# A change to a kernel

A Trainium2 kernel in raw Bass. Each change is traced through the code before it is run; then its result is given, and at the end why.

## The inputs

From the reference program:

~~~python
D_MODEL = 1024
BATCH = 1
SEQ = 256
DEPTH = 1
HEAD_DIM = 64
D_MIX = D_MODEL
MOBA_HEADS = 8
MOBA_BLOCK = 256
MOBA_TOPK = 3
DIFF_HEADS = 4
DIFF_V_DIM = 2 * HEAD_DIM
Q_BLOCK = 128
MOBA_W = MOBA_HEADS * HEAD_DIM
DIFF_QK_W = DIFF_HEADS * 2 * HEAD_DIM
DIFF_V_W = DIFF_HEADS * DIFF_V_DIM
PROJ_COLS = 3 * MOBA_W + 2 * DIFF_QK_W + DIFF_V_W
SPLITS = (MOBA_W, 2 * MOBA_W, 3 * MOBA_W, 3 * MOBA_W + DIFF_QK_W, 3 * MOBA_W + 2 * DIFF_QK_W)
PEER_HEADS = 8
PEER_N_KEYS = 128
PEER_N_EXPERTS = PEER_N_KEYS * PEER_N_KEYS
PEER_D_QUERY = 256
PEER_D_HALF = PEER_D_QUERY // 2
PEER_TOPK = 16
PEER_CHUNK = 128
RMS_EPS = 1e-6
kernel_name = 'hybrid_moba_diffattn_peer_layer'
_drawn_inputs = setup_inputs
def setup_inputs(seed: int = 0) -> dict:
    key = jax.random.key(seed)
    ks = jax.random.split(key, 13)
    f32 = jnp.float32
    def nrm(k, shape, scale):
        return jax.random.normal(k, shape, f32) * scale
    def gain(k, shape):
        return 1.0 + 0.02 * jax.random.normal(k, shape, f32)
    return {
        'x': nrm(ks[0], (BATCH, SEQ, D_MODEL), 1.0),
        'norm1_g': gain(ks[1], (DEPTH, D_MODEL)),
        'w_in': nrm(ks[2], (DEPTH, D_MODEL, PROJ_COLS), D_MODEL ** -0.5),
        'moba_qk_norm_g': gain(ks[3], (DEPTH, 2, HEAD_DIM)),
        'diff_qk_norm_g': gain(ks[4], (DEPTH, 2, HEAD_DIM)),
        'diff_lambda': nrm(ks[5], (DEPTH, 4, HEAD_DIM), 0.1),
        'diff_subln_g': gain(ks[6], (DEPTH, DIFF_V_DIM)),
        'w_out': nrm(ks[7], (DEPTH, D_MIX, D_MODEL), D_MIX ** -0.5),
        'norm2_g': gain(ks[8], (DEPTH, D_MODEL)),
        'peer_w_query': nrm(ks[9], (DEPTH, D_MODEL, PEER_HEADS * PEER_D_QUERY), D_MODEL ** -0.5),
        'peer_sub_keys': nrm(ks[10], (DEPTH, PEER_HEADS, 2, PEER_N_KEYS, PEER_D_HALF), PEER_D_HALF ** -0.5),
        'peer_u': nrm(ks[11], (DEPTH, PEER_N_EXPERTS, D_MODEL), D_MODEL ** -0.5),
        'peer_v': nrm(ks[12], (DEPTH, PEER_N_EXPERTS, D_MODEL), 0.3),
    }
def setup_inputs(seed=0):
    import zlib
    import numpy as np
    out = dict(_drawn_inputs(seed))
    spreads = {}
    factors = {'moba_qk_norm_g': 5.768, 'diff_qk_norm_g': 3.136, 'diff_subln_g': 3.366, 'norm2_g': 3.195}
    for name, (base, spread) in spreads.items():
        noise = np.random.default_rng([zlib.crc32(name.encode()), seed]).standard_normal(out[name].shape)
        drawn = base * np.exp(spread * noise) if base else spread * noise
        out[name] = __import__('jax').numpy.asarray(drawn.astype(out[name].dtype))
    for name, factor in factors.items():
        out[name] = (out[name] * factor).astype(out[name].dtype)
    return out
~~~

## The kernel

This version passes the check below. Parts that the changes do not touch are left out, as marked.

~~~python
import math
from contextlib import ExitStack
import concourse.bass as bass
from concourse import mybir
# ... lines 5 to 10 stand in the diff
P = 128
SEQ = 256
D = 1024
HALVES = SEQ // P
KD = D // P
HEAD = 64
MOBA_HEADS = 8
DIFF_HEADS = 4
COLS = 512
TOPK = 16
PEER_HEADS = 8
N_KEYS = 128
SLOTS = PEER_HEADS * TOPK
HP = PEER_HEADS * 2
TILES = N_KEYS
EPS = 1e-6
LAM_INIT = 0.8 - 0.6 * math.exp(-0.3 * 0)
# ... lines 28 to 34 stand in the diff
MOBA_N = MOBA_HEADS
INSTANCES = MOBA_HEADS + 2 * DIFF_HEADS
MIXES = MOBA_HEADS + DIFF_HEADS
TOK_STEP = 8
G1, G2, GQK, GSUB = 0, 8, 16, 20
N_GAINS = 21
def layer(nc, x, norm1_g, w_in, moba_g, diff_g, diff_lambda, subln_g, w_out, norm2_g, w_query, sub_keys,
          peer_u, peer_v, out):
    keep = ExitStack()
    base = (nc.sbuf_base + 31) // 32 * 32
    class Region:
        def __init__(self, at):
# ... lines 47 to 53 stand in the diff
            return t
# ... lines 55 to 61 stand in the diff
    u_raw = whole.put("u_raw", [P, 2, D])
# ... lines 63 to 80 stand in the diff
    skT = over.put("skT", [P, HP, N_KEYS])
    routing_at = over.at
    bias_t = over.put("bias_t", [P, MOBA_HEADS, 3 * P])
    v_sb = over.put("v_sb", [P, 2, HALVES, COLS])
    x_sb = over.put("x_sb", [P, HALVES, D])
    scaled = over.put("scaled", [P, HALVES, D])
# ... lines 87 to 95 left out
    assert over.at <= arena_at + 4 * SEQ * N_KEYS
    over = Region(stream_at)
    qkT = over.put("qkT", [P, 4, 4, SEQ])
    sk_nat = over.put("sk_nat", [P, HP, P])
    normed = over.put("normed", [P, 2, COLS])
    squares = over.put("squares", [P, 2, COLS])
    logits = over.put("logits", [P, 2, 3 * P])
# ... lines 103 to 126 stand in the diff
        x_loaded = [sem(f"x_loaded{h}") for h in range(HALVES)]
        gains_loaded = sem("gains_loaded")
        lam_loaded = sem("lam_loaded")
        sk_loaded = sem("sk_loaded")
# ... lines 131 to 136 stand in the diff
        bias_ready = sem("bias_ready")
        iota_ready = sem("iota_ready")
        dve_step = sem("dve_step")
# ... lines 140 to 145 left out
        feat_done = sem("feat_done")
# ... lines 147 to 166 left out
        edots_ready = sem("edots_ready")
# ... lines 168 to 174 left out
        xn_lo_done = sem("xn_lo_done")
        query_done = sem("query_done")
        query_ready = sem("query_ready")
        scores_done = sem("scores_done")
        scores_ready = sem("scores_ready")
# ... lines 180 to 185 stand in the diff
        ut_done = sem("ut_done")
        ut_hi_done = sem("ut_hi_done")
        ut_lo_done = sem("ut_lo_done")
        h_done = sem("h_done")
        gelu_done = sem("gelu_done")
        act_done = sem("act_done")
        act_hi_done = sem("act_hi_done")
        act_lo_done = sem("act_lo_done")
# ... lines 194 to 197 left out
        def need(eng, s, value):
            if not isinstance(value, int) or value > 0:
                eng.wait_ge(s, value)
# ... lines 201 to 217 left out
        def _(sp):
# ... lines 219 to 230 left out
            for w in range(1, 12):
                if w >= W_SLOTS:
                    sp.wait_ge(w_used, w - W_SLOTS + 1)
                sp.dma_start(w_ring[:, w % W_SLOTS, :, :], w_source(w)).then_inc(w_loaded[w % W_SLOTS], 16)
                if w == 3:
                    sp.dma_start(sk_nat[:, :, :], sub_keys[0].rearrange("h a n d -> n (h a) d")).then_inc(sk_loaded, 16)
            def load_u(t, p, held=True):
                if held:
                    sp.wait_ge(ut_done, 2 * t - 2)
                sp.dma_start(u_raw[:, p, :], peer_u[0, bass.ds(t * P, P), :]).then_inc(u_loaded[p], 16)
            def load_v(t, p, held=True):
# ... lines 242 to 265 stand in the diff
                sp.dma_start(out[0, h * P:(h + 1) * P, :], gate_m[:, 8 * h:8 * h + 8, :].rearrange("p a b -> p (a b)"))\
                  .then_inc(stored, 16)
            sp.wait_ge(stored, 16 * HALVES)
        @block.gpsimd
        def _(pool):
            pool.memset(ident[:, :], 0.0).then_inc(pool_step, 1)
# ... lines 272 to 279 stand in the diff
            pool.iota(dist[:, P:3 * P], pattern=[[1, 2 * P]], base=-P, channel_multiplier=-1,
                      allow_small_or_imprecise_dtypes=True).then_inc(pool_step, 1)
            pool.wait_ge(pool_step, 3)
            for h in range(MOBA_HEADS - 1, -1, -1):
                if h == 0:
                    pool.wait_ge(pool_step, 3 + MOBA_HEADS - 1)
                pool.tensor_scalar(bias_t[:, h, :], dist[:, :], 2.0 ** -(h + 1), None, ALU.mult).then_inc(pool_step, 1)
            pool.wait_ge(pool_step, 3 + MOBA_HEADS)
            pool.affine_select(out=bias_t[:, :, 0:P], in_=bias_t[:, :, 0:P], compare_op=ALU.is_ge, fill=MASKED,
                               base=0, pattern=[[0, MOBA_HEADS], [-1, P]], channel_multiplier=1)\
                .then_inc(bias_ready, 1)
# ... lines 291 to 296 stand in the diff
                act.wait_ge(x_loaded[h], 16)
                act.activation(scaled[:, h, :], x_sb[:, h, :], ACT.Square, accum_out=tiny["ssq"][:, h:h + 1])\
                   .then_inc(ssq_done, 1)
            act.wait_ge(gainsT_done, 1)
            act.activation(gains[:, :], ps[5][:, 0:N_GAINS], ACT.Copy).then_inc(gains_ready, 1)
# ... lines 302 to 304 left out
            act.activation(gains[:, GQK:GQK + 3:2], gains[:, GQK:GQK + 3:2], ACT.Copy, scale=HEAD ** -0.5)\
# ... lines 306 to 386 left out
            def scores_evac(hp):
                act.wait_ge(scores_done, hp + 1)
                act.activation(scores[:, :, hp, :], ps[hp % 2][:, 0:SEQ].rearrange("p (h n) -> p h n", h=2), ACT.Copy)\
                   .then_inc(scores_ready, 1)
            for hp in range(HP):
                act.wait_ge(query_done, hp + 1)
                if hp >= 2:
                    act.wait_ge(scores_done, hp - 1)
                act.activation(qT[:, hp % 2, :], ps[2 + hp % 2][:, 0:SEQ], ACT.Copy).then_inc(query_ready, 1)
# ... lines 396 to 409 stand in the diff
                    if b == 0:
# ... lines 411 to 443 stand in the diff
                   .then_inc(y_ready, 1)
        @block.vector
        def _(dve):
            steps = [0]
            def mark(ins):
                steps[0] += 1
                ins.then_inc(dve_step, 1)
                return steps[0]
            def link(ins):
                dve.wait_ge(dve_step, mark(ins))
            dve.wait_ge(ssq_done, 2)
            dve.tensor_scalar(tiny["ms"][:, :], tiny["ssq"][:, :], 1.0 / D, EPS, ALU.mult, ALU.add).then_inc(ms_ready, 1)
# ... lines 456 to 466 left out
            for g in range(QK_GROUPS):
                cols = slice(8 * g, 8 * g + 8)
# ... lines 469 to 495 left out
            def mix_diff(i):
# ... lines 497 to 510 left out
                for h, lo, hi in ((0, 0, P), (1, P, 3 * P)):
                    at = mark(dve.tensor_scalar(expd[:, (n + 1) % 4, lo:hi], expd[:, (n + 1) % 4, lo:hi],
                                                tiny["rlam"][:, 2 * i + h:2 * i + h + 1], None, ALU.mult))
                dve.wait_ge(dve_step, at)
                for h, lo, hi in ((0, 0, P), (1, P, 3 * P)):
                    c = h * INSTANCES + n
                    ins = dve.scalar_tensor_tensor(mixed[:, i % 2, lo:hi], expd[:, n % 4, lo:hi], tiny["rsum"][:, c:c + 1],
# ... lines 518 to 527 left out
            for h in range(HALVES):
                c = h * INSTANCES
                at = mark(dve.reciprocal(tiny["rsum"][:, c:c + MOBA_HEADS], tiny["sums"][:, c:c + MOBA_HEADS]))
# ... lines 531 to 537 left out
            for h in range(HALVES):
                dve.wait_ge(d_sq_done, h + 1)
                at = mark(dve.tensor_reduce(tiny["d_ss"][:, 4 * h:4 * h + 4],
# ... lines 541 to 545 left out
            for h in range(HALVES):
                dve.tensor_tensor(scaled[:, h, COLS:D].rearrange("p (h d) -> p h d", d=P),
                                  ps[6 + h][:, :].rearrange("p (h d) -> p h d", d=P),
                                  tiny["d_rs"][:, 4 * h:4 * h + 4].unsqueeze(2).to_broadcast([P, DIFF_HEADS, P]),
                                  ALU.mult).then_inc(mix_ready, 1)
            dve.wait_ge(ssq_done, 2 + 4)
            link(dve.tensor_reduce(tiny["ssq2s"][:, :], tiny["ssq2"][:, :].rearrange("p (h c) -> p h c", c=2), AX.X, ALU.add))
            dve.tensor_scalar(tiny["ms2"][:, :], tiny["ssq2s"][:, :], 1.0 / D, EPS, ALU.mult, ALU.add).then_inc(ms_ready, 1)
            dve.wait_ge(sd_ready, 2)
            link(dve.reciprocal(tiny["rstd2"][:, :], tiny["sd2"][:, :]))
            for h in range(HALVES):
                for c in range(2):
                    ins = dve.tensor_scalar(scaled[:, h, c * COLS:(c + 1) * COLS], ps[4 + 2 * h + c][:, :],
                                            tiny["rstd2"][:, h:h + 1], None, ALU.mult)
                    ins.then_inc(scaled_ready, 1)
            for pair in range(4):
# ... lines 562 to 672 stand in the diff
                   .then_inc(y_ready, 1)
        @block.tensor
        def _(pe):
            mm = pe.matmul
            pe.wait_ge(ident_ready, 1)
            pe.wait_ge(gains_loaded, 16 * 7)
            pe.transpose(ps[5][:, 0:N_GAINS], gain_rows[:, :], ident[0:N_GAINS, 0:N_GAINS]).then_inc(gainsT_done, 1)
# ... lines 680 to 790 left out
            for hp in range(HP):
# ... lines 792 to 794 left out
                if hp >= 2:
                    pe.wait_ge(query_ready, hp - 1)
                for k in range(KD):
                    ins = mm(ps[2 + hp % 2][:, 0:SEQ], w_ring[:, w % W_SLOTS, k, c * P:(c + 1) * P], featT[:, k, :],
                             start=k == 0, stop=k == KD - 1)
                ins.then_inc(query_done, 1)
                if c == 3:
                    pe.wait_ge(query_done, hp + 1)
                    pe.sem_inc(w_used, 1)
# ... lines 804 to 845 stand in the diff
                for h in range(HALVES):
                    for a, b in ((act_hi, v_hi), (act_hi, v_lo), (act_lo, v_hi)):
                        for c in range(2):
# ... lines 849 to 880 stand in the diff
    import numpy as _np
# ... lines 882 to 886 left out
    for name in _INS:
        a = _np.ascontiguousarray(inputs[name])
        arrays[f"in_{name}_dram"] = a
        args.append(nc.dram_tensor(f"in_{name}_dram", a.shape, _mybir.dt.from_np(a.dtype), kind="ExternalInput").ap())
    args.append(nc.dram_tensor("out_0_dram", (1, SEQ, D), _mybir.dt.float32, kind="ExternalOutput").ap())
# ... lines 892 to 894 left out
~~~

## The check

Each version is built for the chip and then run in the instruction-level simulator with its race detector on. The run must end, and the outputs must be finite and agree with the reference within bounds. A version can fail by a data race, a semaphore race, a deadlock, NaN or inf, wrong values, a read of memory that it has not written, or a refusal by the build. The simulator fills memory that was never written with NaN and refuses most reads of bytes that still belong to an earlier tile. The race detector takes semaphore waits and drains, with what follows from them, as order. Queue order serves between TensorE's matmuls and transposes, except in the row-tile case below; on another engine it does not order a compute instruction's write after an earlier compute instruction's read, whatever the distance. It also counts as data races, when nothing orders them, two engines on one PSUM bank and 32-partition quadrant, reads included; two matmuls from different row tiles of one tiling mode into one bank and quadrant; and two Pool instructions in which different Q7 cores both read or both write the same 16 partitions, the cores being counted from each operand's start partition. A wait on an engine's compute instruction covers its earlier compute instructions. Most reads of SBUF or PSUM bytes last written under another tensor's name are refused, padding included.

## Change 1, to the kernel above

~~~diff
--- before.py
+++ after.py
@@ -5,6 +5,7 @@
 F32 = mybir.dt.float32
 F32R = mybir.dt.float32r
 U32 = mybir.dt.uint32
+BF16 = mybir.dt.bfloat16
 ALU = mybir.AluOpType
 ACT = mybir.ActivationFunctionType
 AX = mybir.AxisListType
@@ -28,7 +29,10 @@
 MASKED = -1.0e30
 REMOVED = -3.0e38
 W_SLOTS = 4
-LAG = 8
+TAIL_TILES = 10
+GATE_TILES = 16
+LAG = TAIL_TILES + GATE_TILES
+CAND_ROWS = 17
 BLOCK_ORDER = [0, 1, 3, 4, 2, 5]
 QK_GROUPS = 4 * HALVES
 GROUPS = 6 * HALVES
@@ -47,7 +51,7 @@
             self.at = at
         def put(self, name, shape, dt=F32):
             t = nc.alloc_sbuf_tensor_at(name, shape, dt, offset=self.at)
-            size = 4
+            size = 2 if dt == BF16 else 4
             for n in shape[1:]:
                 size *= n
             self.at += (size + 31) // 32 * 32
@@ -55,7 +59,7 @@
     whole = Region(base)
     ident = whole.put("ident", [P, P])
     gains = whole.put("gains", [P, N_GAINS])
-    routes = whole.put("routes", [P, 3, SEQ])
+    routes = whole.put("routes", [P, 5, SEQ], BF16)
     xn_hi = whole.put("xn_hi", [P, KD, SEQ], F32R)
     xn_lo = whole.put("xn_lo", [P, KD, SEQ], F32R)
     stream_at = whole.at
@@ -63,18 +67,24 @@
     v_raw = whole.put("v_raw", [P, 2, D])
     ut_hi = whole.put("ut_hi", [P, 2, KD, P], F32R)
     ut_lo = whole.put("ut_lo", [P, 2, KD, P], F32R)
-    h_ring = whole.put("h_ring", [P, LAG, SEQ])
+    h_out = whole.put("h_out", [P, 2, SEQ])
+    h_in = whole.put("h_in", [P, 2, SEQ])
+    split_at = whole.at
     act_hi = whole.put("act_hi", [P, 2, SEQ], F32R)
     act_lo = whole.put("act_lo", [P, 2, SEQ], F32R)
-    split_at = whole.at
     v_hi = whole.put("v_hi", [P, 2, D], F32R)
     v_lo = whole.put("v_lo", [P, 2, D], F32R)
+    whole.at += 2048
     arena_at = whole.at
     gate_m = whole.put("gate_m", [P, SEQ, N_KEYS])
     over = Region(split_at)
-    hot1 = over.put("hot1", [P, TOK_STEP, N_KEYS])
-    hot2 = over.put("hot2", [P, TOK_STEP, N_KEYS])
-    iota_row = over.put("iota_row", [P, P])
+    hot2 = over.put("hot2", [P, 2, N_KEYS, TOK_STEP], BF16)
+    hot1 = over.put("hot1", [P, 2, N_KEYS, TOK_STEP], BF16)
+    gated1 = over.put("gated1", [P, 2, 3, N_KEYS, TOK_STEP], BF16)
+    key_no = over.put("key_no", [P, N_KEYS, TOK_STEP], BF16)
+    assert over.at <= arena_at
+    over = Region(split_at)
+    qT = over.put("qT", [P, 2, SEQ])
     over = Region(arena_at)
     w_ring = over.put("w_ring", [P, W_SLOTS, KD, COLS])
     featT = over.put("featT", [P, KD, SEQ])
@@ -103,24 +113,25 @@
     expd = over.put("expd", [P, 4, 3 * P])
     mixed = over.put("mixed", [P, 2, 3 * P])
     probsT = over.put("probsT", [P, 2, 3 * P])
-    assert over.at <= split_at + 16384 - 512
-    over = Region(stream_at)
-    qT = over.put("qT", [P, 2, SEQ])
+    assert over.at <= arena_at - 2048 - 2048
     over = Region(routing_at)
     scores = over.put("scores", [P, HALVES, HP, N_KEYS])
-    key_val = over.put("key_val", [P, HP, TOPK])
-    key_idx = over.put("key_idx", [P, HP, TOPK], U32)
-    key_idf = over.put("key_idf", [P, HP, TOPK])
-    cand = over.put("cand", [P, PEER_HEADS, TOPK, TOPK])
-    match = over.put("match", [P, PEER_HEADS, TOPK, TOPK])
-    best = over.put("best", [P, PEER_HEADS, TOPK])
-    pos = over.put("pos", [P, PEER_HEADS, TOPK], U32)
+    key_val = over.put("key_val", [P, HALVES, HP, TOPK])
+    key_idx = over.put("key_idx", [P, HALVES, HP, TOPK], U32)
+    key_idb = over.put("key_idb", [P, HALVES, HP, TOPK], BF16)
+    cand = over.put("cand", [P, PEER_HEADS, CAND_ROWS * 8])
+    match = over.put("match", [P, PEER_HEADS, TOPK, TOPK], BF16)
+    iota16 = over.put("iota16", [P, TOPK], BF16)
+    best = over.put("best", [P, HALVES, PEER_HEADS, TOPK])
+    pos = over.put("pos", [P, SLOTS], U32)
     pos_u = over.put("pos_u", [P, 2, SLOTS], U32)
-    pos_f = over.put("pos_f", [P, 2, SLOTS])
-    chosen = over.put("chosen", [P, 3, SLOTS])
+    pos_b = over.put("pos_b", [P, 3, SLOTS], BF16)
+    chosen = over.put("chosen", [P, HALVES, 3, SLOTS])
     gsum = over.put("gsum", [P, 2, PEER_HEADS])
+    rest = over.put("rest", [P, 2, P])
     assert over.at <= arena_at + 4 * SEQ * N_KEYS
     with keep:
+        h_spill = nc.dram_tensor("h_spill", (TILES, P, SEQ), F32, kind="Internal").ap()
         ps = [keep.enter_context(nc.psum_tensor(f"bank{i}", [P, COLS], F32)) for i in range(8)]
         def sem(name):
             return keep.enter_context(nc.semaphore(name))
@@ -131,6 +142,8 @@
         w_loaded = [sem(f"w_loaded{i}") for i in range(W_SLOTS)]
         u_loaded = [sem(f"u_loaded{i}") for i in range(2)]
         v_loaded = [sem(f"v_loaded{i}") for i in range(2)]
+        h_stored = [sem(f"h_stored{i}") for i in range(2)]
+        h_loaded = [sem(f"h_loaded{i}") for i in range(2)]
         stored = sem("stored")
         ident_ready = sem("ident_ready")
         pool_step = sem("pool_step")
@@ -180,6 +193,9 @@
         chosen_ready = sem("chosen_ready")
         routesT_done = sem("routesT_done")
         routes_ready = sem("routes_ready")
+        hot1_ready = sem("hot1_ready")
+        gexp_in = sem("gexp_in")
+        gexp_done = sem("gexp_done")
         hot_ready = sem("hot_ready")
         gate_done = sem("gate_done")
         gate_ready = sem("gate_ready")
@@ -242,24 +258,47 @@
                 if held:
                     sp.wait_ge(v_lo_done, t - 1)
                 sp.dma_start(v_raw[:, p, :], peer_v[0, bass.ds(t * P, P), :]).then_inc(v_loaded[p], 16)
-            sp.wait_ge(scores_done, HP)
-            for t in range(2):
-                load_u(t, t, False)
+            def store_h(t, p):
+                sp.wait_ge(gelu_done, t + 1)
+                sp.dma_start(h_spill[bass.ds(t, 1), :, :].rearrange("a p c -> (a p) c"), h_out[:, p, :])\
+                  .then_inc(h_stored[p], 16)
+            def load_h(t, p, held=True):
+                if held:
+                    sp.wait_ge(act_lo_done, t - 1)
+                sp.wait_ge(h_stored[p], (t - p) * 8 + 16)
+                sp.dma_start(h_in[:, p, :], h_spill[bass.ds(t, 1), :, :].rearrange("a p c -> (a p) c"))\
+                  .then_inc(h_loaded[p], 16)
+            sp.wait_ge(feat_done, 8)
+            load_u(0, 0, False)
+            load_u(1, 1, False)
+            load_v(0, 0, False)
+            load_v(1, 1, False)
+            load_u(2, 0)
+            load_u(3, 1)
+            store_h(0, 0)
+            store_h(1, 1)
             with sp.Fori(0, (LAG - 2) // 2) as turn:
-                t = turn * 2 + 2
+                t = turn * 2 + 4
                 for p in range(2):
                     load_u(t + p, p)
+                    store_h(t + (p - 2), p)
             for p in range(2):
-                load_v(p, p, False)
-                load_u(LAG + p, p)
-            with sp.Fori(0, (TILES - (LAG + 2)) // 2) as turn:
+                load_h(p, p, False)
+            with sp.Fori(0, (TILES - LAG - 2) // 2) as turn:
                 t = turn * 2 + (LAG + 2)
                 for p in range(2):
                     load_u(t + p, p)
+                    store_h(t + (p - 2), p)
+                    load_h(t + (p - LAG), p)
                     load_v(t + (p - LAG), p)
-            with sp.Fori(0, LAG // 2) as turn:
-                t = turn * 2 + (TILES - LAG)
-                for p in range(2):
+            for t in range(TILES, TILES + 2):
+                store_h(t - 2, t % 2)
+                load_h(t - LAG, t % 2)
+                load_v(t - LAG, t % 2)
+            with sp.Fori(0, (LAG - 2) // 2) as turn:
+                t = turn * 2 + (TILES + 2 - LAG)
+                for p in range(2):
+                    load_h(t + p, p)
                     load_v(t + p, p)
             sp.wait_ge(y_ready, 4)
             for h in range(HALVES):
@@ -272,8 +311,6 @@
             pool.wait_ge(pool_step, 1)
             pool.affine_select(out=ident[:, :], in_=ident[:, :], compare_op=ALU.not_equal, fill=1.0, base=0,
                                pattern=[[-1, P]], channel_multiplier=1).then_inc(ident_ready, 1)
-            pool.iota(iota_row[:, :], pattern=[[1, P]], base=0, channel_multiplier=0,
-                      allow_small_or_imprecise_dtypes=True).then_inc(iota_ready, 1)
             dist = bias_t[:, 0, :]
             pool.iota(dist[:, 0:P], pattern=[[1, P]], base=0, channel_multiplier=-1,
                       allow_small_or_imprecise_dtypes=True).then_inc(pool_step, 1)
@@ -291,6 +328,11 @@
             pool.affine_select(out=bias_t[:, :, P:3 * P], in_=bias_t[:, :, P:3 * P], compare_op=ALU.is_ge, fill=MASKED,
                                base=P, pattern=[[0, MOBA_HEADS], [-1, 2 * P]], channel_multiplier=1)\
                 .then_inc(bias_ready, 1)
+            pool.wait_ge(feat_done, 12)
+            pool.iota(iota16[:, :], pattern=[[1, TOPK]], base=0, channel_multiplier=0,
+                      allow_small_or_imprecise_dtypes=True).then_inc(iota_ready, 1)
+            pool.iota(key_no[:, :, :], pattern=[[1, N_KEYS], [0, TOK_STEP]], base=0, channel_multiplier=0,
+                      allow_small_or_imprecise_dtypes=True).then_inc(iota_ready, 1)
         @block.scalar
         def _(act):
             for h in range(HALVES):
@@ -396,14 +438,6 @@
                 if hp >= 1:
                     scores_evac(hp - 1)
             scores_evac(HP - 1)
-            for h in range(HALVES):
-                act.wait_ge(edots_ready, 2 * h + 2)
-                act.activation(best[:, :, :], best[:, :, :], ACT.Exp).then_inc(edots_ready, 1)
-            with act.Fori(0, SEQ // TOK_STEP) as i:
-                for b in range(2):
-                    act.wait_ge(gate_done, 2 * i + (b + 1))
-                    act.activation(gate_m[:, bass.ds(i * TOK_STEP + 4 * b, 4), :].rearrange("p a b -> p (a b)"),
-                                   ps[b][:, :], ACT.Copy).then_inc(gate_ready, 1)
             def ut_split(t, p):
                 for b in range(2):
                     need(act, ut_done, 2 * t + (b + 1))
@@ -411,33 +445,54 @@
                         need(act, h_done, t - 1)
                     act.activation(ut_hi[:, p, 4 * b:4 * b + 4, :].rearrange("p a b -> p (a b)"), ps[b][:, :], ACT.Copy)\
                        .then_inc(ut_hi_done, 1)
-            def v_split(t, slot):
-                p = slot % 2
+            def gelu(t, p, bank):
+                need(act, h_done, t + 1)
+                need(act, h_stored[p], (t - p) * 8)
+                act.activation(h_out[:, p, :], ps[bank][:, 0:SEQ], ACT.Gelu).then_inc(gelu_done, 1)
+            def v_split(t, p):
                 need(act, act_done, t + 1)
                 need(act, v_used, t - 1)
-                act.activation(act_hi[:, p, :], h_ring[:, slot, :], ACT.Copy).then_inc(act_hi_done, 1)
+                act.activation(act_hi[:, p, :], h_in[:, p, :], ACT.Copy).then_inc(act_hi_done, 1)
                 need(act, v_loaded[p], (t - p) * 8 + 16)
                 act.activation(v_hi[:, p, :], v_raw[:, p, :], ACT.Copy).then_inc(v_hi_done, 1)
-            def gelu(t, slot):
-                need(act, h_done, t + 1)
-                need(act, act_lo_done, t - (LAG - 1))
-                act.activation(h_ring[:, slot, :], ps[2 + slot % 2][:, 0:SEQ], ACT.Gelu).then_inc(gelu_done, 1)
-            def act_step(s, j, splits_u=True, splits_v=True, gelus=True):
-                if splits_u:
-                    ut_split(s + 1, (j + 1) % 2)
-                if splits_v:
-                    v_split(s - (LAG - 1), (j + 1) % LAG)
-                if gelus:
-                    gelu(s, j % LAG)
             ut_split(0, 0)
-            for s in range(2 * LAG):
-                act_step(s, s, splits_v=s >= LAG - 1)
-            with act.Fori(0, (TILES - LAG - (2 * LAG)) // LAG) as turn:
-                s = turn * LAG + (2 * LAG)
-                for j in range(LAG):
-                    act_step(s + j, j)
-            for s in range(TILES - LAG, TILES + LAG - 1):
-                act_step(s, s, splits_u=s + 1 < TILES, gelus=s < TILES)
+            for s in range(TAIL_TILES):
+                ut_split(s + 1, (s + 1) % 2)
+                gelu(s, s % 2, 2)
+                if s in (3, 8):
+                    h = s // 5
+                    act.wait_ge(gexp_in, h + 1)
+                    act.activation(best[:, h, :, :], best[:, h, :, :], ACT.Exp).then_inc(gexp_done, 1)
+            def gate_evac(i, n):
+                act.wait_ge(gate_done, 4 * i + (n + 1))
+                act.activation(gate_m[:, bass.ds(i * 16 + 4 * n, 4), :].rearrange("p a b -> p (a b)"), ps[3][:, :],
+                               ACT.Copy).then_inc(gate_ready, 1)
+            with act.Fori(0, GATE_TILES // 2) as turn:
+                for p in range(2):
+                    i = turn * 2 + p
+                    s = i + TAIL_TILES
+                    gate_evac(i, 0)
+                    ut_split(s + 1, 1 - p)
+                    gate_evac(i, 1)
+                    gate_evac(i, 2)
+                    gelu(s, p, 2)
+                    gate_evac(i, 3)
+            v_split(0, 0)
+            with act.Fori(0, (TILES - LAG - 2) // 2) as turn:
+                for p in range(2):
+                    s = turn * 2 + (LAG + p)
+                    ut_split(s + 1, 1 - p)
+                    v_split(s - (LAG - 1), 1 - p)
+                    gelu(s, p, 2 + p)
+            for s in range(TILES - 2, TILES):
+                if s + 1 < TILES:
+                    ut_split(s + 1, (s + 1) % 2)
+                v_split(s - (LAG - 1), (s + 1) % 2)
+                gelu(s, s % 2, 2 + s % 2)
+            with act.Fori(0, (LAG - 2) // 2) as turn:
+                for p in range(2):
+                    v_split(turn * 2 + (TILES - LAG + 1 + p), 1 - p)
+            v_split(TILES - 1, 1)
             act.wait_ge(v_used, TILES)
             for c in range(2):
                 act.activation(gate_m[:, 4 * c:4 * c + 4, :].rearrange("p a b -> p (a b)"), ps[4 + c][:, :], ACT.Copy)\
@@ -562,111 +617,146 @@
                 dve.wait_ge(xn_hi_done, pair + 1)
                 dve.tensor_tensor(xn_lo[:, 2 * pair:2 * pair + 2, :], featT[:, 2 * pair:2 * pair + 2, :],
                                   xn_hi[:, 2 * pair:2 * pair + 2, :].bitcast(F32), ALU.subtract).then_inc(xn_lo_done, 1)
-            dve.wait_ge(iota_ready, 1)
-            for h in range(HALVES):
-                if h:
-                    dve.wait_ge(routesT_done, h)
-                def top16(n, values, found, index):
-                    for r in range(2):
-                        marks = []
-                        for i in range(n):
-                            if r == 0 and n == HP:
-                                dve.wait_ge(scores_ready, i + 1)
-                            marks.append(mark(dve.max(found(i, r), values(i))))
-                        for i in range(n):
-                            dve.wait_ge(dve_step, marks[i])
-                            marks[i] = mark(dve.max_index(index(i, r), found(i, r), values(i)))
+            dve.wait_ge(iota_ready, 2)
+            for hp in range(HP):
+                dve.wait_ge(scores_ready, hp + 1)
+                for r in range(2):
+                    val = [key_val[:, h, hp, 8 * r:8 * r + 8] for h in range(HALVES)]
+                    at = [mark(dve.max(val[h], scores[:, h, hp, :])) for h in range(HALVES)]
+                    for h in range(HALVES):
+                        dve.wait_ge(dve_step, at[h])
+                        last = mark(dve.max_index(key_idx[:, h, hp, 8 * r:8 * r + 8], val[h], scores[:, h, hp, :]))
                         if r == 0:
-                            for i in range(n):
-                                dve.wait_ge(dve_step, marks[i])
-                                marks[i] = mark(dve.match_replace(values(i), found(i, r), values(i), REMOVED))
-                            dve.wait_ge(dve_step, marks[-1])
-                    dve.wait_ge(dve_step, marks[-1])
-                top16(HP, lambda i: scores[:, h, i, :], lambda i, r: key_val[:, i, 8 * r:8 * r + 8],
-                      lambda i, r: key_idx[:, i, 8 * r:8 * r + 8])
-                link(dve.tensor_copy(key_idf[:, :, :], key_idx[:, :, :]))
-                pairs = key_val[:, :, :].rearrange("p (h a) k -> p h a k", a=2)
-                shape = [P, PEER_HEADS, TOPK, TOPK]
-                link(dve.tensor_tensor(cand[:, :, :, :], pairs[:, :, 0, :].unsqueeze(3).to_broadcast(shape),
-                                       pairs[:, :, 1, :].unsqueeze(2).to_broadcast(shape), ALU.add))
-                top16(PEER_HEADS, lambda i: cand[:, i, :, :].rearrange("p a b -> p (a b)"),
-                      lambda i, r: best[:, i, 8 * r:8 * r + 8], lambda i, r: pos[:, i, 8 * r:8 * r + 8])
-                wide = [P, PEER_HEADS, TOPK]
-                link(dve.tensor_copy(gsum[:, 0, :], best[:, :, 0]))
-                dve.tensor_tensor(best[:, :, :], best[:, :, :], gsum[:, 0, :].unsqueeze(2).to_broadcast(wide), ALU.subtract)\
-                   .then_inc(edots_ready, 1)
-                flat = pos[:, :, :].rearrange("p h k -> p (h k)")
-                mark(dve.tensor_scalar(pos_u[:, 0, :], flat, 4, None, ALU.logical_shift_right))
-                link(dve.tensor_scalar(pos_u[:, 1, :], flat, TOPK - 1, None, ALU.bitwise_and))
-                link(dve.tensor_copy(pos_f[:, :, :], pos_u[:, :, :]))
-                idx = key_idf[:, :, :].rearrange("p (h a) k -> p h a k", a=2)
+                            at[h] = mark(dve.match_replace(scores[:, h, hp, :], val[h], scores[:, h, hp, :], REMOVED))
+                    dve.wait_ge(dve_step, at[0])
+            dve.wait_ge(dve_step, last)
+            def ut_rest_half(t, p, b):
+                need(dve, ut_hi_done, 2 * t + (b + 1))
+                if b == 0:
+                    need(dve, h_done, t - 1)
+                dve.tensor_tensor(ut_lo[:, p, 4 * b:4 * b + 4, :].rearrange("p a b -> p (a b)"), ps[b][:, :],
+                                  ut_hi[:, p, 4 * b:4 * b + 4, :].rearrange("p a b -> p (a b)").bitcast(F32),
+                                  ALU.subtract).then_inc(ut_lo_done, 1)
+            def ut_rest(t, p):
+                ut_rest_half(t, p, 0)
+                ut_rest_half(t, p, 1)
+            def routes_of(h):
+                cols = slice(h * P, (h + 1) * P)
+                dve.wait_ge(routesT_done, h + 1)
+                mark(dve.tensor_copy(routes[:, 0:2, cols], ps[3][:, 0:2 * P].rearrange("p (a t) -> p a t", a=2)))
+                link(dve.tensor_copy(routes[:, 2, cols], ps[3][:, 2 * P:3 * P]))
+                link(dve.tensor_tensor(rest[:, 0, :], ps[3][:, 2 * P:3 * P], routes[:, 2, cols], ALU.subtract))
+                link(dve.tensor_copy(routes[:, 3, cols], rest[:, 0, :]))
+                link(dve.tensor_tensor(rest[:, 1, :], rest[:, 0, :], routes[:, 3, cols], ALU.subtract))
+                dve.tensor_copy(routes[:, 4, cols], rest[:, 1, :]).then_inc(routes_ready, 1)
+            ut_rest(0, 0)
+            shape = [P, PEER_HEADS, TOPK, TOPK]
+            wide = [P, PEER_HEADS, TOPK]
+            for h in range(HALVES):
+                tile = 5 * h
+                link(dve.tensor_copy(key_idb[:, h, :, :], key_idx[:, h, :, :]))
+                v1, v2 = (key_val[:, h, a::2, :] for a in range(2))
+                mark(dve.tensor_tensor(cand[:, :, 0:TOPK], v1[:, :, 0:1].to_broadcast(wide), v2, ALU.add))
+                grid = [P, PEER_HEADS, TOPK - 1, 8]
+                link(dve.tensor_tensor(cand[:, :, TOPK:].rearrange("p h (a b) -> p h a b", b=8),
+                                       v1[:, :, 1:].unsqueeze(3).to_broadcast(grid),
+                                       v2[:, :, 0:8].unsqueeze(2).to_broadcast(grid), ALU.add))
+                ut_rest(tile + 1, (tile + 1) % 2)
+                pos_h = pos[:, :].rearrange("p (h k) -> p h k", k=TOPK)
+                for r in range(2):
+                    top = slice(8 * r, 8 * r + 8)
+                    at = [mark(dve.max(best[:, h, i, top], cand[:, i, :])) for i in range(PEER_HEADS)]
+                    for i in range(PEER_HEADS):
+                        dve.wait_ge(dve_step, at[i])
+                        at[i] = mark(dve.max_index(pos_h[:, i, top], best[:, h, i, top], cand[:, i, :]))
+                    if r == 0:
+                        ut_rest(tile + 2, (tile + 2) % 2)
+                        for i in range(PEER_HEADS):
+                            dve.wait_ge(dve_step, at[i])
+                            at[i] = mark(dve.match_replace(cand[:, i, :], best[:, h, i, top], cand[:, i, :], REMOVED))
+                    dve.wait_ge(dve_step, at[-1])
+                ut_rest(tile + 3, (tile + 3) % 2)
+                link(dve.tensor_copy(gsum[:, 0, :], best[:, h, :, 0]))
+                dve.tensor_tensor(best[:, h, :, :], best[:, h, :, :], gsum[:, 0, :].unsqueeze(2).to_broadcast(wide),
+                                  ALU.subtract).then_inc(gexp_in, 1)
+                mark(dve.tensor_scalar(pos_u[:, 0, :], pos[:, :], 3, None, ALU.logical_shift_right))
+                link(dve.tensor_scalar(pos_u[:, 1, :], pos[:, :], 7, None, ALU.bitwise_and))
+                mark(dve.tensor_scalar(pos_b[:, 0, :], pos_u[:, 0, :], -1.0, 0.0, ALU.add, ALU.max))
+                link(dve.tensor_scalar(pos_b[:, 2, :], pos_u[:, 0, :], 1.0, 8.0, ALU.is_equal, ALU.mult))
+                link(dve.tensor_tensor(pos_b[:, 1, :], pos_u[:, 1, :], pos_b[:, 2, :], ALU.add))
+                ut_rest(tile + 4, (tile + 4) % 2)
                 m3 = match[:, :, :, :].rearrange("p h s k -> p (h s) k")
                 for a in range(2):
-                    link(dve.tensor_tensor(m3, pos_f[:, a, :].unsqueeze(2).to_broadcast([P, SLOTS, TOPK]),
-                                           iota_row[:, 0:TOPK].unsqueeze(1).to_broadcast([P, SLOTS, TOPK]), ALU.is_equal))
+                    link(dve.tensor_tensor(m3, pos_b[:, a, :].unsqueeze(2).to_broadcast([P, SLOTS, TOPK]),
+                                           iota16[:, :].unsqueeze(1).to_broadcast([P, SLOTS, TOPK]), ALU.is_equal))
                     link(dve.tensor_tensor(match[:, :, :, :], match[:, :, :, :],
-                                           idx[:, :, a, :].unsqueeze(2).to_broadcast(shape), ALU.mult))
-                    link(dve.tensor_reduce(chosen[:, a, :], m3, AX.X, ALU.add))
-                dve.wait_ge(edots_ready, 2 * h + 3)
-                link(dve.tensor_reduce(gsum[:, 0, :], best[:, :, :], AX.X, ALU.add))
+                                           key_idb[:, h, a::2, :].unsqueeze(2).to_broadcast(shape), ALU.mult))
+                    link(dve.tensor_reduce(chosen[:, h, a, :], m3, AX.X, ALU.add))
+                    if a == 0:
+                        ut_rest(tile + 5, (tile + 5) % 2)
+                dve.wait_ge(gexp_done, h + 1)
+                link(dve.tensor_reduce(gsum[:, 0, :], best[:, h, :, :], AX.X, ALU.add))
                 link(dve.reciprocal(gsum[:, 1, :], gsum[:, 0, :]))
-                dve.tensor_tensor(chosen[:, 2, :].rearrange("p (h k) -> p h k", k=TOPK), best[:, :, :],
+                dve.tensor_tensor(chosen[:, h, 2, :].rearrange("p (h k) -> p h k", k=TOPK), best[:, h, :, :],
                                   gsum[:, 1, :].unsqueeze(2).to_broadcast(wide), ALU.mult).then_inc(chosen_ready, 1)
-                dve.wait_ge(routesT_done, h + 1)
-                dve.tensor_copy(routes[:, :, h * P:(h + 1) * P], ps[h][:, 0:3 * P].rearrange("p (a t) -> p a t", a=3))\
-                   .then_inc(routes_ready, 1)
+                dve.wait_ge(chosen_ready, h + 1)
+                if h:
+                    routes_of(0)
+            routes_of(1)
             dve.wait_ge(routes_ready, HALVES)
-            def hot_rows(i, first):
+            def hot_rows(i, b, first):
+                if not first:
+                    dve.wait_ge(gate_done, 4 * i + (2 * b - 2))
+                cols = bass.ds(i * 16 + b * TOK_STEP, TOK_STEP)
+                full = [P, N_KEYS, TOK_STEP]
+                def row(a):
+                    return routes[:, a, cols].unsqueeze(1).to_broadcast(full)
+                dve.tensor_tensor(hot1[:, b, :, :], key_no[:, :, :], row(0), ALU.is_equal).then_inc(hot1_ready, 1)
+                dve.tensor_tensor(hot2[:, b, :, :], key_no[:, :, :], row(1), ALU.is_equal).then_inc(hot_ready, 1)
+                dve.wait_ge(hot1_ready, 2 * i + (b + 1))
+                for a in range(3):
+                    dve.tensor_tensor(gated1[:, b, a, :, :], hot1[:, b, :, :], row(2 + a), ALU.mult).then_inc(hot_ready, 1)
+            def gate_step(i, p, first):
                 for b in range(2):
-                    if not first:
-                        dve.wait_ge(gate_done, 2 * i + (b - 1))
-                    for j in range(4 * b, 4 * b + 4):
-                        tok = i * TOK_STEP + j
-                        dve.tensor_scalar(hot1[:, j, :], iota_row[:, :], routes[:, 0, bass.ds(tok, 1)],
-                                          routes[:, 2, bass.ds(tok, 1)], ALU.is_equal, ALU.mult)
-                        ins = dve.tensor_scalar(hot2[:, j, :], iota_row[:, :], routes[:, 1, bass.ds(tok, 1)], None, ALU.is_equal)
-                    ins.then_inc(hot_ready, 1)
-            hot_rows(0, True)
-            with dve.Fori(1, SEQ // TOK_STEP) as i:
-                hot_rows(i, False)
-            def gated(t, slot):
-                need(dve, gelu_done, t + 1)
-                dve.tensor_tensor(h_ring[:, slot, :], h_ring[:, slot, :],
+                    hot_rows(i, b, first)
+                    ut_rest_half(i + (TAIL_TILES + 1), 1 - p, b)
+            gate_step(0, 0, True)
+            gate_step(1, 1, False)
+            with dve.Fori(0, GATE_TILES // 2 - 1) as turn:
+                for p in range(2):
+                    gate_step(turn * 2 + (2 + p), p, False)
+            def gated(t, p):
+                need(dve, h_loaded[p], (t - p) * 8 + 16)
+                dve.tensor_tensor(h_in[:, p, :], h_in[:, p, :],
                                   gate_m[:, :, bass.ds(t, 1)].rearrange("p c a -> p (c a)"), ALU.mult).then_inc(act_done, 1)
-            def ut_rest(t, p):
-                for b in range(2):
-                    need(dve, ut_hi_done, 2 * t + (b + 1))
-                    if b == 0:
-                        need(dve, h_done, t - 1)
-                    dve.tensor_tensor(ut_lo[:, p, 4 * b:4 * b + 4, :].rearrange("p a b -> p (a b)"), ps[b][:, :],
-                                      ut_hi[:, p, 4 * b:4 * b + 4, :].rearrange("p a b -> p (a b)").bitcast(F32),
-                                      ALU.subtract).then_inc(ut_lo_done, 1)
-            def v_rest(t, slot):
-                p = slot % 2
+            def v_rest(t, p):
                 need(dve, act_hi_done, t + 1)
                 need(dve, v_used, t - 1)
-                dve.tensor_tensor(act_lo[:, p, :], h_ring[:, slot, :], act_hi[:, p, :].bitcast(F32), ALU.subtract)\
+                dve.tensor_tensor(act_lo[:, p, :], h_in[:, p, :], act_hi[:, p, :].bitcast(F32), ALU.subtract)\
                    .then_inc(act_lo_done, 1)
                 need(dve, v_hi_done, t + 1)
                 dve.tensor_tensor(v_lo[:, p, :], v_raw[:, p, :], v_hi[:, p, :].bitcast(F32), ALU.subtract)\
                    .then_inc(v_lo_done, 1)
-            def dve_step_of(s, j, splits_u=True, splits_v=True):
-                if splits_v:
-                    gated(s - (LAG - 1), (j + 1) % LAG)
-                if splits_u:
-                    ut_rest(s + 1, (j + 1) % 2)
-                if splits_v:
-                    v_rest(s - (LAG - 1), (j + 1) % LAG)
             dve.wait_ge(gate_ready, SEQ // 4)
-            ut_rest(0, 0)
-            for s in range(2 * LAG):
-                dve_step_of(s, s, splits_v=s >= LAG - 1)
-            with dve.Fori(0, (TILES - LAG - (2 * LAG)) // LAG) as turn:
-                s = turn * LAG + (2 * LAG)
-                for j in range(LAG):
-                    dve_step_of(s + j, j)
-            for s in range(TILES - LAG, TILES + LAG - 1):
-                dve_step_of(s, s, splits_u=s + 1 < TILES)
+            gated(0, 0)
+            v_rest(0, 0)
+            with dve.Fori(0, (TILES - LAG - 2) // 2) as turn:
+                for p in range(2):
+                    s = turn * 2 + (LAG + p)
+                    gated(s - (LAG - 1), 1 - p)
+                    ut_rest(s + 1, 1 - p)
+                    v_rest(s - (LAG - 1), 1 - p)
+            for s in range(TILES - 2, TILES):
+                gated(s - (LAG - 1), (s + 1) % 2)
+                if s + 1 < TILES:
+                    ut_rest(s + 1, (s + 1) % 2)
+                v_rest(s - (LAG - 1), (s + 1) % 2)
+            with dve.Fori(0, (LAG - 2) // 2) as turn:
+                for p in range(2):
+                    gated(turn * 2 + (TILES - LAG + 1 + p), 1 - p)
+                    v_rest(turn * 2 + (TILES - LAG + 1 + p), 1 - p)
+            gated(TILES - 1, 1)
+            v_rest(TILES - 1, 1)
             dve.wait_ge(v_used, TILES)
             for c in range(2):
                 dve.tensor_copy(gate_m[:, 8 + 4 * c:12 + 4 * c, :].rearrange("p a b -> p (a b)"), ps[6 + c][:, :])\
@@ -804,42 +894,21 @@
                 if hp:
                     key_scores(hp - 1)
             key_scores(HP - 1)
-            for h in range(HALVES):
-                pe.wait_ge(chosen_ready, h + 1)
-                pe.wait_ge(scores_ready, HP)
-                for a in range(3):
-                    ins = pe.transpose(ps[h][:, a * P:(a + 1) * P], chosen[:, a, :], ident[:, :])
-                ins.then_inc(routesT_done, 1)
-            def gate_tokens(i, first):
-                for b in range(2):
-                    pe.wait_ge(hot_ready, 2 * i + (b + 1))
-                    if not first:
-                        pe.wait_ge(gate_ready, 2 * i + (b - 1))
-                    for j in range(4):
-                        ins = mm(ps[b][:, j * P:(j + 1) * P], hot2[:, 4 * b + j, :], hot1[:, 4 * b + j, :],
-                                 start=True, stop=True)
-                    ins.then_inc(gate_done, 1)
-            pe.wait_ge(routes_ready, HALVES)
-            gate_tokens(0, True)
-            with pe.Fori(1, SEQ // TOK_STEP) as i:
-                gate_tokens(i, False)
-            def transposes(t, p, first=False):
+            def transposes(t, p):
                 need(pe, u_loaded[p], (t - p) * 8 + 16)
                 for b in range(2):
-                    if not first:
-                        need(pe, ut_lo_done, 2 * t + (b - 1))
+                    need(pe, ut_lo_done, 2 * t + (b - 1))
                     for i in range(4):
                         k = 4 * b + i
                         ins = pe.transpose(ps[b][:, i * P:(i + 1) * P], u_raw[:, p, k * P:(k + 1) * P], ident[:, :])
                     ins.then_inc(ut_done, 1)
-            def x_dot_u(t, p):
-                need(pe, ut_lo_done, 2 * t + 2)
-                need(pe, gelu_done, t - 1)
-                for k in range(KD):
+            def x_dot_u(t, p, bank, ks):
+                for k in ks:
                     for n, (a, b) in enumerate(((ut_hi, xn_hi), (ut_hi, xn_lo), (ut_lo, xn_hi))):
-                        ins = mm(ps[2 + p][:, 0:SEQ], a[:, p, k, :], b[:, k, :], start=k == 0 and n == 0,
+                        ins = mm(ps[bank][:, 0:SEQ], a[:, p, k, :], b[:, k, :], start=k == 0 and n == 0,
                                  stop=k == KD - 1 and n == 2)
-                ins.then_inc(h_done, 1)
+                if KD - 1 in ks:
+                    ins.then_inc(h_done, 1)
             def times_v(t, p):
                 need(pe, act_lo_done, t + 1)
                 need(pe, v_lo_done, t + 1)
@@ -849,32 +918,68 @@
                             ins = mm(ps[4 + 2 * h + c][:, :], a[:, p, h * P:(h + 1) * P], b[:, p, c * COLS:(c + 1) * COLS],
                                      start=False, stop=True, skip_group_check=True)
                 ins.then_inc(v_used, 1)
+            pe.wait_ge(xn_lo_done, 4)
+            pe.wait_ge(scores_ready, HP)
+            transposes(0, 0)
+            for s in range(TAIL_TILES):
+                transposes(s + 1, (s + 1) % 2)
+                need(pe, ut_lo_done, 2 * s + 2)
+                need(pe, gelu_done, s)
+                x_dot_u(s, s % 2, 2, range(KD))
+                if s % 5 == 4:
+                    h = s // 5
+                    pe.wait_ge(chosen_ready, h + 1)
+                    if h:
+                        pe.wait_ge(routes_ready, h)
+                    for a in range(3):
+                        ins = pe.transpose(ps[3][:, a * P:(a + 1) * P], chosen[:, h, a, :], ident[:, :])
+                    ins.then_inc(routesT_done, 1)
+            pe.wait_ge(routes_ready, HALVES)
+            def gate_tokens(i, n, first):
+                b = n // 2
+                if n % 2 == 0:
+                    pe.wait_ge(hot_ready, 8 * i + (4 * b + 4))
+                if not first:
+                    pe.wait_ge(gate_ready, 4 * i + n)
+                for j in range(4):
+                    tok = 4 * (n % 2) + j
+                    for a in range(3):
+                        ins = mm(ps[3][:, j * P:(j + 1) * P], hot2[:, b, :, tok], gated1[:, b, a, :, tok],
+                                 start=a == 0, stop=a == 2)
+                ins.then_inc(gate_done, 1)
+            def gate_step(i, p, first):
+                t = i + TAIL_TILES
+                gate_tokens(i, 0, first)
+                transposes(t + 1, 1 - p)
+                gate_tokens(i, 1, False)
+                pe.wait_ge(ut_lo_done, t * 2 + 2)
+                pe.wait_ge(gelu_done, t)
+                x_dot_u(t, p, 2, range(0, KD // 2))
+                gate_tokens(i, 2, False)
+                x_dot_u(t, p, 2, range(KD // 2, KD))
+                gate_tokens(i, 3, False)
+            gate_step(0, 0, True)
+            gate_step(1, 1, False)
+            with pe.Fori(0, GATE_TILES // 2 - 1) as turn:
+                for p in range(2):
+                    gate_step(turn * 2 + (2 + p), p, False)
             pe.wait_ge(gate_ready, SEQ // 4)
-            pe.wait_ge(xn_lo_done, 4)
-            transposes(0, 0, first=True)
-            for p in range(2):
-                transposes(p + 1, (p + 1) % 2)
-                x_dot_u(p, p)
-            with pe.Fori(0, (LAG - 2) // 2) as turn:
-                s = turn * 2 + 2
-                for p in range(2):
-                    transposes(s + (p + 1), (p + 1) % 2)
-                    x_dot_u(s + p, p)
-            with pe.Fori(0, (TILES - 2 - LAG) // 2) as turn:
-                s = turn * 2 + LAG
-                for p in range(2):
-                    transposes(s + (p + 1), (p + 1) % 2)
-                    x_dot_u(s + p, p)
-                    times_v(s + (p - LAG), p)
-            for s in (TILES - 2, TILES - 1):
-                if s + 1 < TILES:
-                    transposes(s + 1, (s + 1) % 2)
-                x_dot_u(s, s % 2)
-                times_v(s - LAG, s % 2)
+            pe.wait_ge(gelu_done, LAG)
+            def full_step(s, p, last=False):
+                if not last:
+                    transposes(s + 1, 1 - p)
+                need(pe, ut_lo_done, 2 * s + 2)
+                need(pe, gelu_done, s - 1)
+                x_dot_u(s, p, 2 + p, range(KD))
+                times_v(s - LAG, p)
+            with pe.Fori(0, (TILES - LAG - 2) // 2) as turn:
+                for p in range(2):
+                    full_step(turn * 2 + (LAG + p), p)
+            full_step(TILES - 2, 0)
+            full_step(TILES - 1, 1, last=True)
             with pe.Fori(0, LAG // 2) as turn:
-                s = turn * 2 + (TILES - LAG)
-                for p in range(2):
-                    times_v(s + p, p)
+                for p in range(2):
+                    times_v(turn * 2 + (TILES - LAG + p), p)
 _INS = ['x', 'norm1_g', 'w_in', 'moba_qk_norm_g', 'diff_qk_norm_g', 'diff_lambda', 'diff_subln_g', 'w_out', 'norm2_g',
         'peer_w_query', 'peer_sub_keys', 'peer_u', 'peer_v']
 def kernel(**inputs):
~~~

### Trace

1. Hunks in diff order.
- Constants: `BF16`, `TAIL_TILES = 10`, `GATE_TILES = 16`, `LAG = 26`, `CAND_ROWS = 17`.
- Layout: `routes` becomes bf16 with 5 rows; `h_ring` becomes `h_out`/`h_in`; `hot1`, `hot2`, `gated1`, `key_no` lie at `split_at`; `qT` moves there too. Some of the routing buffers gain a half dimension, plus `iota16`, `pos_b`, `rest`.
- DRAM `h_spill`; semaphores `h_stored`, `h_loaded`, `hot1_ready`, `gexp_in`, `gexp_done`.
- SP: earlier loads of u and v, spills and reloads of h.
- Pool: `iota16` and `key_no` after `feat_done` 12.
- ACT, DVE, PE: routing and gate building are interleaved with the first 26 tiles; bank 2 holds h, bank 3 routes and gates.
- DVE: the per-head top 16 is now a loop over `hp`, with both halves together.

2. Space. From `stream_at`: u_raw 0-8K, v_raw 8-16K, ut_hi 16-24K, ut_lo 24-32K, h_out 32-34K, h_in 34-36K, act_hi 36-38K, act_lo 38-40K, v_hi 40-48K, v_lo 48-56K, gap 56-58K. The one-hot overlay is 4+4+12+2 = 22K from 36K, ending at 58K, exactly `arena_at`. The attention overlay ends at probsT, 47K, under its bound of 54K. Printed total: 512+96+2560+16384+59392+131072 = 210016 bytes; the old one is 20064+61440+131072 = 212576. The new sum is smaller, so it fits.

3. Overlays. Does `iota16` land on live data? It falls inside `scaled`, whose PE readers signal `feat_done`; three feature passes of four pairs would give 12, though the increments are left out. `qT` at 36-38K is reused by `hot2`; DVE has waited for `scores_ready` 16, which follows PE's reads of qT. `key_no` at 56-58K meets neither v_lo nor probsT. act_hi and v_hi are written only after `act_done` from `gated(0, 0)`, itself behind `gate_ready` 64. Each is ordered as far as the printed lines reach.

4. SP rings. `load_u(2, 0)` needs `ut_done` 2, which `transposes(0)` gives. The first loop has 12 turns, t = 4 to 26: `load_u(4)` needs 6, and `store_h(2)` needs `gelu_done` 3. The second has 50 turns, t = 28 to 126: `store_h(26)` and `load_h(2)` (wait `act_lo_done` 1). `gelu(t)` waits `h_stored[p]` at (t-p)*8, which is 16 for t = 2 and 192 for t = 24. A single store per parity is therefore in flight. `load_h` waits for its own store's full count, so the DRAM read is ordered.

5. Routing deadlock? ACT stops at s = 3 on `gexp_in` 1, after ut_split(4) and gelu(3). gelu(3) needs x_dot_u(3), hence `ut_lo_done` 8, given by `ut_rest(tile + 3)`, which precedes `gexp_in`. DVE's ut_rest(5) follows, and needs ut_split(5), issued after the exp. The second half has the same spacing at s = 8 with tiles 6 to 10. PE's second route transposes wait `routes_ready` 1, and `routes_of(0)` runs after `chosen_ready` 2, already incremented by then. No cycle appears.

6. Candidate pruning. Are top-16 pairs lost? Row 0 keeps 16 columns, the others 8. A pair (1, 8) is dominated by 2*9 = 18 pairs, so it is not needed. For position 9, `>> 3` gives 1, row max(0, 0) = 0, column 1+8 = 9. For position 16 the shift gives 2, row 1, column 0. For 135 it gives 16, row 15, column 7. Indices up to 127 are exact in bf16, and the gate is split into three bf16 pieces. Values hold.

7. Gate step. `hot_rows(i, b)` waits `gate_done` at 4i+2b-2: for i = 1, b = 0 that is 2, the two groups that read buffer 0 at i = 0. PE waits `hot_ready` 8i+4b+4, four increments per buffer. Bank 3 is protected by `gate_ready` 4i+n. `hot1` is read by DVE's own multiplies, but PE's wait on their `hot_ready` puts them before the rewrite.

8. The new top-16 loop over `scores`, h = 0 and 1, hp = 0, r = 0. With step numbers: max(h0) = 1, max(h1) = 2; wait 1; `dve.max_index(...)` on h0 = 3; then `at[h] = mark(dve.match_replace(scores[:, h, hp, :], ...))` = 4; wait 2; max_index h1 = 5; match_replace h1 = 6; then `dve.wait_ge(dve_step, at[0])` waits for 4.

9. Is match_replace (4) ordered after max_index (3)? Step 3 reads `scores[:, 0, 0, :]` and step 4 writes those same bytes. No wait stands between them; the last wait before was for 1. On VectorE queue order does not order a write after an earlier read under the check's rule. The removed `top16` had `dve.wait_ge(dve_step, marks[i])` between exactly these two, with `marks[i]` taken from max_index. The replacement drops it. The `cand` loop keeps it: it waits `at[i]`, taken from max_index, before its match_replace. This pair is unordered. The same holds for 5 and 6.

10. Next trip, r = 1: `dve.max(val[h], scores[:, h, hp, :])` for h1 reads bytes that step 6 wrote, while the only wait was for 4. That is a same-engine read after write with no wait. The Trainium skill's VectorE page says the drain between Vector operations does not make such a read safe, and a semaphore is needed. A second unordered pair follows, since `at[0]` covers only half 0. On the chip the intervening max might hide it, but the detector counts only waits and drains.

11. Could a later wait help? For hp = 1, `scores_ready` 2 comes from ACT and says nothing about earlier DVE steps. `dve.wait_ge(dve_step, last)` stands after the whole loop. Neither lies between the pairs.

12. Remaining tail: `times_v(s - LAG)` runs s = 26 to 127, then 26 more, totalling 128 as `v_used` requires. ACT's and DVE's last loops cover tiles 103 to 126, then 127. Nothing fails there.

13. Weighing: the overlays, rings and counts hold. Steps 9 and 10 give accesses to `scores` with no order between them, on every schedule, in the first turn of the routing loop. The forecast is a data race report on `scores`, with match_replace after max_index first.

Verdict before the run: it fails with a data race (chance of passing: 5 in 100).

### Result

The version failed with a data race.

~~~text
RaceCondition: Single-core race (core 0)
READ(scores_112) without proper synchronization with prior op WRITE(scores_112) which is DVE instruction #149, but this READ is only synchronized with DVE instructions through #147.
Prior Instruction I-1382 : DVE MatchReplace out=[dt.float32@scores_112_set+2048:[[4096, 128], [1, 128]]] in=[dt.float32@key_val_113_set+256:[[512, 128], [1, 8]], dt.float32@scores_112_set+2048:[[4096, 128], [1, 128]]] imm_value=-3e+38  update:S[dve_step]++1
Current Instruction I-1385 : DVE Max out=[dt.float32@key_val_113_set+264:[[512, 128], [1, 8]]] in=[dt.float32@scores_112_set+2048:[[4096, 128], [1, 128]]]  update:S[dve_step]++1
~~~

## Trying a fix

Step 10 found this pair: instruction #149, I-1382, is its step 6, the half 1 match_replace; I-1385 is the half 1 max at r = 1, and #147 is its step 4, all that `at[0]` covers. The end wait must cover both halves. Step 9's write after read needs its own wait.

~~~diff
--- before.py
+++ after.py
@@ -628,6 +628,7 @@
                         last = mark(dve.max_index(key_idx[:, h, hp, 8 * r:8 * r + 8], val[h], scores[:, h, hp, :]))
                         if r == 0:
+                            dve.wait_ge(dve_step, last)
                             at[h] = mark(dve.match_replace(scores[:, h, hp, :], val[h], scores[:, h, hp, :], REMOVED))
-                    dve.wait_ge(dve_step, at[0])
+                    dve.wait_ge(dve_step, at[-1])
             dve.wait_ge(dve_step, last)
             def ut_rest_half(t, p, b):
~~~

Waiting for `last` puts each match_replace after the max_index that reads the same scores, and `at[-1]` puts both replacements before the r = 1 maxima. Both waits name steps already issued, so no cycle or new count arises, and no space changes. The `cand` loop already has both waits. The remaining risk is a second fault in the routing, gate or spill code, or in overlays whose left-out lines cannot be checked; the printed counts favour a pass. Chance of passing: 82 in 100.

The patched version passed the check.

The pass confirms step 10's fault as cured. The patch adds more order than the reported pair needs: half 0's second max now waits for half 1's replacement, and each `match_replace` for its `max_index`. "Step 9's write after read needs its own wait" is not confirmed. The patched version was not run on a chip.

## Why change 1 failed

The rule that decides the case, from the check and the Trainium skill's VectorE page, is that queue order and the drain after each VectorE operation do not make a same-engine read after write safe; the check wants a semaphore wait or a drain instruction between the two. Before the change, `top16` closed round 0 with `dve.wait_ge(dve_step, marks[-1])`, which named the last match_replace and so covered every earlier one.

That page also measured that one intervening DVE op removes the staleness in its cases, and half 0's max lies between here. Harm on a chip is thus unclear (not run).

The trace in hindsight. Step 10 decided it, and holds.

Step 13 is false in "match_replace after max_index first": the report is a max after a match_replace. Step 9's pairs were issued earlier than the reported read, and the message names neither. It thus gives no support to step 9 as a fault under the check, though the check's stated rule on a write after an earlier read speaks for it. The patched version puts a wait there, so its pass does not settle the question.

Step 6's "dominated by 2*9 = 18 pairs" counts (1, 8) itself; 17 others dominate it, still enough to exclude it from 16.

The patched version's pass settles the check's doubts in steps 2 to 7 and 12. Step 3 rested on left-out `feat_done` increments.

To carry over. When a per-item loop on VectorE is regrouped to interleave two halves, check that the wait before each half's next read covers that half's own last write, not only the first half's.
